# A change to a kernel

A Trainium2 kernel in raw Bass. Each change is traced through the code before it is run; then its result is given, and at the end why.

## The inputs

From the reference program:

~~~python
D_MODEL = 1024
BATCH = 1
SEQ = 1024
DEPTH = 2
CHUNK = 64
HEAD_DIM = 64
RMS_EPS = 1e-6
NEG_INF = -1e30
N_HEADS_A = (D_MODEL // 2) // HEAD_DIM
LEFT_CHUNKS_A = 8
REL_CLIP_A = 256
N_HEADS_B = (D_MODEL // 2) // HEAD_DIM
N_KV_B = max(1, N_HEADS_B // 4)
WINDOW_B = 128
BAND_B = WINDOW_B // CHUNK
T5_BUCKETS = 32
T5_MAX_DIST = 128
D_QA = N_HEADS_A * HEAD_DIM
D_QB = N_HEADS_B * HEAD_DIM
D_KVB = N_KV_B * HEAD_DIM
D_IN_AB = 3 * D_QA + D_QB + 2 * D_KVB
D_AB = D_QA + D_QB
SPLITS_AB = (D_QA, 2 * D_QA, 3 * D_QA, 3 * D_QA + D_QB, 3 * D_QA + D_QB + D_KVB)
GMLP_BLOCK = 128
C_GROUPS = 8
C_WIDTH = D_MODEL
D_FF_DENSE = ((8 * D_MODEL // 3 + 255) // 256) * 256
N_EXPERTS = 8
TOP_K = 2
D_FF_EXPERT = 7 * D_MODEL // 2
kernel_name = "hybrid_chunk_stream_encoder"
_drawn_inputs = setup_inputs
def setup_inputs(seed: int = 0) -> dict:
    key = jax.random.key(seed)
    ks = jax.random.split(key, 24)
    f32 = jnp.float32
    d = D_MODEL
    def nrm(k, shape, scale):
        return jax.random.normal(k, shape, f32) * scale
    def gain(k, n):
        return 1.0 + 0.02 * jax.random.normal(k, (n,), f32)
    return {
        "x": nrm(ks[0], (BATCH, SEQ, d), 1.0),
        "norm1_l0": gain(ks[1], d),
        "w_in_l0": nrm(ks[2], (d, D_IN_AB), d ** -0.5),
        "rel_bias_a_l0": nrm(ks[3], (N_HEADS_A, 2 * REL_CLIP_A + 1), 0.1),
        "sinks_b_l0": nrm(ks[4], (N_HEADS_B,), 0.5),
        "w_out_l0": nrm(ks[5], (D_AB, d), D_AB ** -0.5),
        "norm2_l0": gain(ks[6], d),
        "ffn_gate_l0": nrm(ks[7], (d, D_FF_DENSE), d ** -0.5),
        "ffn_up_l0": nrm(ks[8], (d, D_FF_DENSE), d ** -0.5),
        "ffn_down_l0": nrm(ks[9], (D_FF_DENSE, d), D_FF_DENSE ** -0.5),
        "norm1_l1": gain(ks[10], d),
        "w_in_l1": nrm(ks[11], (d, 2 * C_WIDTH), d ** -0.5),
        "v_norm_l1": gain(ks[12], C_WIDTH),
        "w_spatial_l1": nrm(ks[13], (C_GROUPS, GMLP_BLOCK, GMLP_BLOCK), GMLP_BLOCK ** -0.5),
        "b_spatial_l1": 1.0 + 0.1 * jax.random.normal(ks[14], (C_GROUPS, GMLP_BLOCK), f32),
        "w_out_l1": nrm(ks[15], (C_WIDTH, d), C_WIDTH ** -0.5),
        "norm2_l1": gain(ks[16], d),
        "router_l1": nrm(ks[17], (d, N_EXPERTS), d ** -0.5),
        "exp_gate_l1": nrm(ks[18], (N_EXPERTS, d, D_FF_EXPERT), d ** -0.5),
        "exp_up_l1": nrm(ks[19], (N_EXPERTS, d, D_FF_EXPERT), d ** -0.5),
        "exp_down_l1": nrm(ks[20], (N_EXPERTS, D_FF_EXPERT, d), D_FF_EXPERT ** -0.5),
        "t5_bias": nrm(ks[21], (T5_BUCKETS, N_HEADS_B), 0.1),
        "final_norm": gain(ks[22], d),
    }
def setup_inputs(seed=0):
    import zlib
    import numpy as np
    out = dict(_drawn_inputs(seed))
    spreads = {}
    factors = {'norm1_l0': 4.27,
     'rel_bias_a_l0': 2.74,
     'sinks_b_l0': 8.0,
     'v_norm_l1': 49.698,
     'final_norm': 22.537,
     'norm2_l0': 8.0,
     'norm1_l1': 4.22,
     'b_spatial_l1': 3.507,
     'norm2_l1': 16.334,
     't5_bias': 3.315}
    for name, (base, spread) in spreads.items():
        noise = np.random.default_rng([zlib.crc32(name.encode()), seed]).standard_normal(out[name].shape)
        drawn = base * np.exp(spread * noise) if base else spread * noise
        out[name] = __import__('jax').numpy.asarray(drawn.astype(out[name].dtype))
    for name, factor in factors.items():
        out[name] = (out[name] * factor).astype(out[name].dtype)
    return out
~~~

## The kernel

This version passes the check below. Parts that the changes do not touch are left out, as marked.

~~~python
from contextlib import ExitStack
import numpy as np
import concourse.bass as bass
from concourse import mybir
F32 = mybir.dt.float32
F32R = mybir.dt.float32r
U32 = mybir.dt.uint32
I32 = mybir.dt.int32
ALU = mybir.AluOpType
ACT = mybir.ActivationFunctionType
AX = mybir.AxisListType
P = 128
D = 1024
T = 1024
KD = D // P
HALF = T // 2
NT = T // P
CHUNK = 64
HD = 64
NEG = -1e30
EPS = 1e-6
LEFT_A, LEFT_B = 8, 1
TILES_A = (LEFT_A + 2) * CHUNK // P
TILES_B = 2
REL_CLIP = 256
PAIRS_A = PAIRS_B = 4
F_DENSE = 2816
F_EXP = 3584
NE = 8
NG = 8
CAP = 384
WIDTHS = (240, 256, 272, 288, 304, 336, CAP)
PIECES = -(-T // CAP)
NCAND = PIECES * NE
SLOTS = 2 * T + CAP
def t5_onehot():
    width = P + TILES_B * P - 1
    rel = TILES_B * P - 1 - np.arange(width)
    n = np.abs(rel)
    large = 8 + (np.log(np.maximum(n, 1).astype(np.float32) / np.float32(8))
                 / np.float32(np.log(128 / 8)) * np.float32(8)).astype(np.int32)
    large = np.minimum(large, 15)
    bucket = np.where(rel < 0, 16, 0) + np.where(n < 8, n, large)
    return (bucket[None, :] == np.arange(32)[:, None]).astype(np.float32)
EXT_A = P + TILES_A * P - 1
EXT_B = P + TILES_B * P - 1
def build(nc, io):
    ctx = ExitStack()
    with ctx:
        def sem(name):
            return ctx.enter_context(nc.semaphore(name))
        def sb(name, shape, dt=F32, scope=ctx):
            return scope.enter_context(nc.sbuf_tensor(name, shape, dt))
# ... lines 54 to 64 left out
        ps = ctx.enter_context(nc.psum_tensor("ps", [P, 8 * 512], F32))
        def bank(b, n=512, off=0):
            return ps[:, 512 * b + off:512 * b + off + n]
        scope = ExitStack()
        qh, ql, kh, kl = (sb(n, [P, T], F32R, scope) for n in ("qh", "ql", "kh", "kl"))
        vh, vl = (sb(n, [P, NT, P], F32R, scope) for n in ("vh", "vl"))
        scope.close()
# ... lines 72 to 100 left out
        s1b = ExitStack()
        bias = sb("bias", [P, 2, TILES_A * P], F32, s1b)
        prob = sb("prob", [P, 2, 2, TILES_A * P], F32, s1b)
        pth = sb("pth", [P, 2, TILES_A * P], F32R, s1b)
        ptl = sb("ptl", [P, 2, TILES_A * P], F32R, s1b)
# ... lines 106 to 139 left out
        before = sb("before", [P, NT + 1, NE], F32, s4)
# ... lines 141 to 161 left out
        h_d = nc.dram_tensor("h_d", [P, KD, T], F32)
        xrow_d = nc.dram_tensor("xrow_d", [T, D], F32)
        hrow_d = nc.dram_tensor("hrow_d", [T, D], F32)
        yrow_d = nc.dram_tensor("yrow_d", [SLOTS, D], F32)
        tok_d = nc.dram_tensor("tok_d", [SLOTS, 1], U32)
        extA_d = nc.dram_tensor("extA_d", [8, EXT_A], F32)
        extB_d = nc.dram_tensor("extB_d", [8, EXT_B], F32)
        tabA_d = nc.dram_tensor("tabA_d", [8, P, TILES_A * P], F32)
        tabB_d = nc.dram_tensor("tabB_d", [8, P, TILES_B * P], F32)
# ... lines 171 to 180 left out
        bank_full, pj_hi, pj_lo = sem("bank_full"), sem("pj_hi"), sem("pj_lo")
        bias_in, sink_in, sink_cp = sem("bias_in"), sem("sink_in"), sem("sink_cp")
        sc, ttr, nmax, ex, es, st2, pn = (sem(n) for n in ("sc", "ttr", "nmax", "ex", "es", "st2", "pn"))
        tr, pt_hi, pt_lo, pv, y_a, y_d = (sem(n) for n in ("tr", "pt_hi", "pt_lo", "pv", "y_a", "y_d"))
        sp_hi, sp_lo, h_in, op_mm, op_add = (sem(n) for n in ("sp_hi", "sp_lo", "h_in", "op_mm", "op_add"))
        r_in, r_hi, r_lo, lg_mm, lg_cp, r_own, rk_mm = (sem(n) for n in ("r_in", "r_hi", "r_lo", "lg_mm", "lg_cp", "r_own", "rk_mm"))
# ... lines 187 to 197 left out
        def load_units(sp, src, q, c):
            for j in (2 * c, 2 * c + 1):
                if not (isinstance(q, int) and q == 0):
                    sp.wait_ge(lo_done, 4 * q + j - 3)
                sp.dma_start(wraw[:, j], src[:, j - 2 * c]).then_inc(raw[j], 16)
        def hi_part(act, q, j):
            act.wait_ge(raw[j], 16 * q + 16)
            if not (isinstance(q, int) and q == 0):
                act.wait_ge(unit_used, 4 * q + j - 3)
            act.activation(wh[:, j], wraw[:, j], ACT.Copy).then_inc(hi_done, 1)
        def lo_part(dve, q, j):
            dve.wait_ge(hi_done, 4 * q + j + 1)
            dve.tensor_tensor(wl[:, j], wraw[:, j], wh[:, j].bitcast(F32),
                              ALU.subtract).then_inc(lo_done, 1)
        def product(pe, out, a_hi, a_lo, b_hi, b_lo, first, last):
            pe.matmul(out, a_hi, b_hi, start=first, stop=False)
            pe.matmul(out, a_hi, b_lo, start=False, stop=False)
            return pe.matmul(out, a_lo, b_hi, start=False, stop=last)
        def wtile(w, j, k):
            return w[:, j, k * P:(k + 1) * P]
        def norm_act(act, n, src, half, dst, whole=None):
            cols = slice(half * HALF, half * HALF + HALF)
            for k in range(KD):
                if 8 * n + k - 1 > 0:
                    act.wait_ge(n_squ, 8 * n + k - 1)
                act.activation(sq[:, k % 2], src[:, k, cols], ACT.Square).then_inc(n_sq, 1)
            act.wait_ge(n_squ, 8 * n + 8)
            act.activation(rs[:], bank(7), ACT.Sqrt, bias=epsc[:, 0:1], scale=1.0 / D).then_inc(n_rs, 1)
            for k in range(KD):
                act.wait_ge(n_t, 8 * n + k + 1)
                act.activation(dst(0, k), whole[:, k, cols] if whole else tb[:, k % 2], ACT.Copy).then_inc(n_hi, 1)
        def norm_dve(dve, n, src, half, g, dst, whole=None):
            cols = slice(half * HALF, half * HALF + HALF)
            dve.wait_ge(n_rs, n + 1)
            dve.reciprocal(rstd[:], rs[:]).then_inc(n_rstd, 1)
            dve.wait_ge(n_rstd, n + 1)
            def low(k):
                dve.wait_ge(n_hi, 8 * n + k + 1)
                dve.tensor_tensor(dst(1, k), whole[:, k, cols] if whole else tb[:, k % 2], dst(0, k).bitcast(F32), ALU.subtract).then_inc(n_lo, 1)
            for k in range(KD):
                if 8 * n + k - 1 > 0:
                    dve.wait_ge(n_lo, 8 * n + k - 1)
                dve.scalar_tensor_tensor(whole[:, k, cols] if whole else tb[:, k % 2], src[:, k, cols], gains[:, g, k:k + 1], rstd[:],
                                         ALU.mult, ALU.mult).then_inc(n_t, 1)
                if k >= 1:
                    low(k - 1)
            low(KD - 1)
        def norm_pe(pe, n):
            for k in range(KD):
                pe.wait_ge(n_sq, 8 * n + k + 1)
                pe.matmul(bank(7), ones[:], sq[:, k % 2], start=k == 0, stop=k == KD - 1).then_inc(n_squ, 1)
        def xdst(half):
            return lambda part, k: (xh, xl)[part][:, k, half * HALF:half * HALF + HALF]
        def proj_qk_pe(pe, q, j, b):
            pe.wait_ge(lo_done, 4 * q + j + 1)
            for half in range(2):
                c = slice(half * HALF, half * HALF + HALF)
                for k in range(KD):
                    mm = product(pe, bank(b + half), wtile(wh, j, k), wtile(wl, j, k), xh[:, k, c], xl[:, k, c],
                                 k == 0, k == KD - 1)
                mm.then_inc((bank_full, unit_used)[half], 1)
        def proj_v_pe(pe, q, j, b, units):
            pe.wait_ge(lo_done, 4 * q + j + units)
            for t in range(NT):
                o = bank(b + t // 4, P, P * (t % 4))
                c = slice(t * P, t * P + P)
                for k in range(KD):
                    mm = product(pe, o, xh[:, k, c], xl[:, k, c], wtile(wh, j, k), wtile(wl, j, k),
                                 k == 0, k == KD - 1)
                if t == 3:
                    mm.then_inc(bank_full, 1)
            mm.then_inc(unit_used, units)
        def evac_pairs(hi, lo, b):
            if len(hi.shape) == 3:
                return [(bank(b + g).rearrange("p (a c) -> p a c", c=P), hi[:, 4 * g:4 * g + 4], lo[:, 4 * g:4 * g + 4])
                        for g in range(2)]
            return [(bank(b + g), hi[:, g * HALF:g * HALF + HALF], lo[:, g * HALF:g * HALF + HALF]) for g in range(2)]
        def evac_act(act, m, used, hi, lo, b):
            for g, (src, h_, _) in enumerate(evac_pairs(hi, lo, b)):
                if g == 0:
                    act.wait_ge(bank_full, m + 1)
                else:
                    act.wait_ge(unit_used, used)
                act.activation(h_, src, ACT.Copy).then_inc(pj_hi, 1)
        def evac_dve(dve, e, hi, lo, b):
            for g, (src, h_, l_) in enumerate(evac_pairs(hi, lo, b)):
                dve.wait_ge(pj_hi, e + g + 1)
                dve.tensor_tensor(l_, src, h_.bitcast(F32), ALU.subtract).then_inc(pj_lo, 1)
        Y_OUT = bank(5, 256, 256)
        def tiles_of(t, n):
            return min(t + 1, n)
        def attend_pe(pe, p, e, n):
            def scores(t, h):
                nk = tiles_of(t, n)
                if t >= 1:
                    pe.wait_ge(ttr, 16 * p + 2 * t + h - 1)
                hp = slice(h * HD, h * HD + HD)
                tc = slice(t * P, t * P + P)
                k0 = (t + 1 - nk) * P
                for c0 in range(0, nk * P, 512):
                    w = min(512, nk * P - c0)
                    kc = slice(k0 + c0, k0 + c0 + w)
                    mm = product(pe, bank(2 * h, w, c0), qh[hp, tc], ql[hp, tc], kh[hp, kc], kl[hp, kc], True, True)
                mm.then_inc(sc, 1)
            pe.wait_ge(pj_lo, e)
            scores(0, 0)
            scores(0, 1)
            for t in range(NT):
                nk = tiles_of(t, n)
                if t + 1 < NT:
                    scores(t + 1, 0)
                    scores(t + 1, 1)
                if t >= 1:
                    pe.wait_ge(y_a, 8 * p + t)
                    pe.wait_ge(y_d, 8 * p + t)
                for h in range(2):
                    pe.wait_ge(pn, 16 * p + 2 * t + h + 1)
                    if t >= 1:
                        pe.wait_ge(pt_lo, 16 * p + 2 * t + h - 1)
                    for kk in range(nk):
                        mm = pe.transpose(bank(4 + 2 * h, P, P * kk), prob[:, t % 2, h, kk * P:kk * P + P], ident[:])
                    mm.then_inc(tr, 1)
                pe.wait_ge(pt_lo, 16 * p + 2 * t + 2)
                for kk in range(nk):
                    vt = t + 1 - nk + kk
                    mm = product(pe, Y_OUT, vh[:, vt], vl[:, vt], pth[:, :, kk * P:kk * P + P],
                                 ptl[:, :, kk * P:kk * P + P], kk == 0, kk == nk - 1)
                mm.then_inc(pv, 1)
            pe.wait_ge(ttr, 16 * p + 16)
            pe.wait_ge(pt_lo, 16 * p + 16)
            pe.wait_ge(y_a, 8 * p + 8)
            pe.wait_ge(y_d, 8 * p + 8)
        def attend_dve(dve, p, n, sink):
            def softmax_a(t, h):
                w = tiles_of(t, n) * P
                dve.wait_ge(sc, 16 * p + 2 * t + h + 1)
                if t == 0 and h == 0:
                    dve.wait_ge(bias_in, 16 * p + 16)
                    if sink:
                        dve.wait_ge(sink_cp, p - PAIRS_A + 1)
                if t >= 2:
                    dve.wait_ge(tr, 16 * p + 2 * t + h - 3)
                dve.sem_inc(past, 1)
                dve.tensor_tensor_reduce(prob[:, t % 2, h, 0:w], bank(2 * h, w), bias[:, h, (n * P - w):n * P],
                                         1.0 / 8, sinkp[:, h:h + 1] if sink else -3e38, ALU.add, ALU.max,
                                         stat[:, h, 0:1]).then_inc(ttr, 1)
                dve.wait_ge(ttr, 16 * p + 2 * t + h + 1)
                dve.tensor_scalar(stat[:, h, 1:2], stat[:, h, 0:1], -1.0, None, ALU.mult).then_inc(nmax, 1)
            def softmax_b(t, h):
                w = tiles_of(t, n) * P
                s = 16 * p + 2 * t + h
                dve.wait_ge(ex, s + 1)
                total = stat[:, h, 2:3]
                if sink:
                    dve.tensor_tensor(stat[:, h, 4:5], stat[:, h, 2:3], stat[:, h, 3:4], ALU.add).then_inc(es, 1)
                    dve.wait_ge(es, s - 16 * PAIRS_A + 1)
                    total = stat[:, h, 4:5]
                dve.reciprocal(stat[:, h, 5:6], total).then_inc(st2, 1)
                dve.wait_ge(st2, s + 1)
                dve.tensor_scalar(prob[:, t % 2, h, 0:w], prob[:, t % 2, h, 0:w], stat[:, h, 5:6], None,
                                  ALU.mult).then_inc(pn, 1)
            softmax_a(0, 0)
            softmax_a(0, 1)
            softmax_b(0, 0)
            softmax_b(0, 1)
            for t in range(NT):
                w = tiles_of(t, n) * P
                if t + 1 < NT:
                    softmax_a(t + 1, 0)
                    softmax_a(t + 1, 1)
                for h in range(2):
                    dve.wait_ge(pt_hi, 16 * p + 2 * t + h + 1)
                    dve.tensor_tensor(ptl[:, h, 0:w], bank(4 + 2 * h, w), pth[:, h, 0:w].bitcast(F32),
                                      ALU.subtract).then_inc(pt_lo, 1)
                if t + 1 < NT:
                    softmax_b(t + 1, 0)
                    softmax_b(t + 1, 1)
                dve.wait_ge(pv, 8 * p + t + 1)
                dve.tensor_copy(yT[HD:P, p, t * P:t * P + P], Y_OUT[HD:P, P:2 * P]).then_inc(y_d, 1)
        def attend_act(act, p, n, sink):
            if sink:
                act.activation(sinkp[:], sinks[:, bass.ds(2 * (p - PAIRS_A), 2)], ACT.Copy).then_inc(sink_cp, 1)
                act.wait_ge(sink_cp, p - PAIRS_A + 1)
            def exps(t, h):
                w = tiles_of(t, n) * P
                act.wait_ge(nmax, 16 * p + 2 * t + h + 1)
                if sink:
                    act.activation(stat[:, h, 3:4], sinkp[:, h:h + 1], ACT.Exp, bias=stat[:, h, 1:2])
                act.activation(prob[:, t % 2, h, 0:w], prob[:, t % 2, h, 0:w], ACT.Exp, bias=stat[:, h, 1:2],
                               accum_out=stat[:, h, 2:3]).then_inc(ex, 1)
            exps(0, 0)
            exps(0, 1)
            for t in range(NT):
                w = tiles_of(t, n) * P
                if t + 1 < NT:
                    exps(t + 1, 0)
                    exps(t + 1, 1)
                if t >= 1:
                    act.wait_ge(pv, 8 * p + t)
                for h in range(2):
                    act.wait_ge(tr, 16 * p + 2 * t + h + 1)
                    act.activation(pth[:, h, 0:w], bank(4 + 2 * h, w), ACT.Copy).then_inc(pt_hi, 1)
                act.wait_ge(pv, 8 * p + t + 1)
                act.activation(yT[0:HD, p, t * P:t * P + P], Y_OUT[0:HD, 0:P], ACT.Copy).then_inc(y_a, 1)
        def split_act(act, n):
            if n == 0:
                act.wait_ge(y_a, 64)
                act.wait_ge(y_d, 64)
            else:
                act.wait_ge(z_add, 32)
                act.wait_ge(unit_used, 4 * Q_OUT1)
            for k in range(KD):
                act.activation(xh[:, k], yT[:, k], ACT.Copy).then_inc(sp_hi, 1)
        def split_dve(dve, n):
            for k in range(KD):
                dve.wait_ge(sp_hi, 8 * n + k + 1)
                dve.tensor_tensor(xl[:, k], yT[:, k], xh[:, k].bitcast(F32), ALU.subtract).then_inc(sp_lo, 1)
        def out_proj_pe(pe, q0, n):
            with pe.Fori(0, 2) as i:
                for j in range(4):
                    proj_qk_pe(pe, i + q0, j, 2 * j)
                pe.wait_ge(op_add, 8 * i + (16 * n + 8))
        def out_proj_act(act, q0, n):
            with act.Fori(0, 2) as i:
                for j in range(4):
                    hi_part(act, i + (q0 + 1), j)
        def out_proj_dve(dve, q0, n):
            m0 = (M_OUT0, M_OUT1)[n]
            with dve.Fori(0, 2) as i:
                for j in range(4):
                    for half in range(2):
                        if half == 0:
                            dve.wait_ge(bank_full, 4 * i + (m0 + j + 1))
                        else:
                            dve.wait_ge(unit_used, 4 * i + (4 * q0 + j + 1))
                        o = hT[:, bass.ds(4 * i + j, 1), half * HALF:half * HALF + HALF].rearrange("p a t -> p (a t)")
                        dve.tensor_tensor(o, o, bank(2 * j + half), ALU.add).then_inc(op_add, 1)
                    lo_part(dve, i + (q0 + 1), j)
        def units(eng, q0, phi, n, body, first=0):
            full, rest = divmod(n, 4)
            if full:
                with eng.Fori(0, full) as i:
                    for r in range(4):
                        body(i + (q0 + (phi + r) // 4), (phi + r) % 4, 4 * i + (first + r))
            for r in range(4 * full, n):
                body(q0 + (phi + r) // 4, (phi + r) % 4, first + r)
        def gate_up_pe(pe, q0, phi, nf, n, xs, f0):
            def body(q, j, u):
                par, up = (j - phi) % 4 // 2, (j - phi) % 2
                pe.wait_ge(lo_done, 4 * q + j + 1)
                if up:
                    pe.wait_ge(mul_done, u + f0 + 1)
                else:
                    pe.wait_ge(silu_done, u + f0 + 1)
                for k in range(KD):
                    mm = product(pe, bank(2 * up + par, n), wtile(wh, j, k), wtile(wl, j, k),
                                 xs[0][:, k, 0:n], xs[1][:, k, 0:n], k == 0, k == KD - 1)
                mm.then_inc(unit_used, 1)
            tiles(pe, q0, phi, nf, body)
        def tiles(eng, q0, phi, nf, body):
            with eng.Fori(0, nf // 2) as i:
                for r in range(4):
                    body(i + (q0 + (phi + r) // 4), (phi + r) % 4, 2 * i + r // 2)
        def gate_up_act(act, q0, phi, nf, n, a_hi, f0, buf):
            def body(q, j, f):
                par, up = (j - phi) % 4 // 2, (j - phi) % 2
                if not up:
                    act.wait_ge(unit_used, 4 * q + j + 1)
                    act.wait_ge(act_lo, f + f0 + 1)
                    act.activation(buf[:, par, 0:n], bank(par, n), ACT.Silu).then_inc(silu_done, 1)
                hi_part(act, q + 1, j)
                if up:
                    act.wait_ge(mul_done, f + f0 + 3)
                    o = a_hi[:, bass.ds(f, 1), 0:n].rearrange("p a t -> p (a t)")
                    act.activation(o, buf[:, par, 0:n], ACT.Copy).then_inc(act_hi, 1)
            tiles(act, q0, phi, nf, body)
        def gate_up_dve(dve, q0, phi, nf, n, a_hi, a_lo, f0, buf):
            def body(q, j, f):
                par, up = (j - phi) % 4 // 2, (j - phi) % 2
                if up:
                    dve.wait_ge(silu_done, f + f0 + 3)
                    dve.wait_ge(unit_used, 4 * q + j + 1)
                    dve.tensor_tensor(buf[:, par, 0:n], buf[:, par, 0:n], bank(2 + par, n), ALU.mult).then_inc(mul_done, 1)
                lo_part(dve, q + 1, j)
                if up:
                    dve.wait_ge(act_hi, f + f0 + 1)
                    oh, ol = (a[:, bass.ds(f, 1), 0:n].rearrange("p a t -> p (a t)") for a in (a_hi, a_lo))
                    dve.tensor_tensor(ol, buf[:, par, 0:n], oh.bitcast(F32), ALU.subtract).then_inc(act_lo, 1)
            tiles(dve, q0, phi, nf, body)
        def down_pe(pe, q0, phi, nf, n, a_hi, a_lo, b):
            def body(q, j, u, first=False, last=False):
                pe.wait_ge(lo_done, 4 * q + j + 1)
                for ff in range(2):
                    rh, rl = (a[:, bass.ds(2 * u + ff, 1), 0:n].rearrange("p a t -> p (a t)") for a in (a_hi, a_lo))
                    for d in range(4):
                        c = slice(512 * ff + P * d, 512 * ff + P * d + P)
                        mm = product(pe, bank(b + d, n), wh[:, j, c], wl[:, j, c], rh, rl,
                                     first and ff == 0, last and ff == 1)
                mm.then_inc(unit_used, 1)
            nu = nf // 2
            body(q0, phi, 0, first=True)
            full = (nu - 2) // 4
            units(pe, q0 + (phi + 1) // 4, (phi + 1) % 4, 4 * full, body, first=1)
            for r in range(1 + 4 * full, nu):
                body(q0 + (phi + r) // 4, (phi + r) % 4, r, last=r == nu - 1)
        def feed_act(act, q0, phi, n):
            units(act, q0 + 1, phi, n, lambda q, j, u: hi_part(act, q, j))
        def feed_dve(dve, q0, phi, n):
            units(dve, q0 + 1, phi, n, lambda q, j, u: lo_part(dve, q, j))
        def at(u):
            return divmod(u, 4)
        NF_D = F_DENSE // P
        U_DENSE = 32
        PER_DENSE = 3 * NF_D
        Q_V = (U_DENSE + 2 * PER_DENSE) // 4
        Q_U, Q_OUT1, Q_MOE = Q_V + 2, Q_V + 4, Q_V + 6
        def dense_dst(part, k):
            return (xdh, xdl)[part][:, k]
        def dense_pe(pe):
            for half in range(2):
                u0 = U_DENSE + half * PER_DENSE
                norm_pe(pe, 2 + half)
                pe.wait_ge(n_lo, 8 * (3 + half))
                gate_up_pe(pe, *at(u0), NF_D, HALF, (xdh, xdl), half * NF_D)
                pe.wait_ge(act_lo, (half + 1) * NF_D + 2)
                down_pe(pe, *at(u0 + 2 * NF_D), NF_D, HALF, ah, al, 4)
                down_pe(pe, *at(u0 + 2 * NF_D + NF_D // 2), NF_D, HALF, ah, al, 0)
                pe.wait_ge(y_add, 8 * half + 8)
        def dense_act(act):
            for half in range(2):
                u0 = U_DENSE + half * PER_DENSE
                if half == 0:
                    act.wait_ge(op_add, 16)
                else:
                    act.wait_ge(y_add, 8)
                norm_act(act, 2 + half, hT, half, dense_dst)
                gate_up_act(act, *at(u0), NF_D, HALF, ah, half * NF_D, st)
                feed_act(act, *at(u0 + 2 * NF_D), NF_D)
        def dense_dve(dve):
            for half in range(2):
                u0 = U_DENSE + half * PER_DENSE
                norm_dve(dve, 2 + half, hT, half, 1, dense_dst)
                gate_up_dve(dve, *at(u0), NF_D, HALF, ah, al, half * NF_D, st)
                for part in range(2):
                    u1 = u0 + 2 * NF_D + part * (NF_D // 2)
                    feed_dve(dve, *at(u1), NF_D // 2)
                    dve.wait_ge(unit_used, u1 + NF_D // 2)
                    for d in range(4):
                        o = hT[:, 4 * part + d, half * HALF:half * HALF + HALF]
                        dve.tensor_tensor(o, o, bank((4, 0)[part] + d), ALU.add).then_inc(y_add, 1)
        def mix_pe(pe):
            norm_pe(pe, 4)
            norm_pe(pe, 5)
            pe.wait_ge(n_lo, 48)
            for half in range(2):
                if half == 1:
                    pe.wait_ge(v_gelu, NT)
                for j in range(4):
                    pe.wait_ge(lo_done, 4 * (Q_V + half) + j + 1)
                    for kk in range(2):
                        k = 2 * j + kk
                        for t in range(NT):
                            c = slice(t * P, t * P + P)
                            mm = product(pe, bank(t), xh[:, k, c], xl[:, k, c], wh[:, j, 512 * kk:512 * kk + 512],
                                         wl[:, j, 512 * kk:512 * kk + 512], k == 0, k == KD - 1)
                    mm.then_inc(unit_used, 1)
            pe.wait_ge(v_gelu, 2 * NT)
            pe.wait_ge(ws_lo, 1)
            with pe.Fori(0, 2) as i:
                for j in range(4):
# ... lines 568 to 573 left out
                    for t in range(NT):
                        mm = product(pe, bank(b + 2 + t // 4, P, P * (t % 4)), vgh[:, t], vgl[:, t], wgh, wgl, True, True)
                    mm.then_inc(sv_mm, 1)
                pe.wait_ge(z_add, 16 * i + 16)
            pe.wait_ge(sp_lo, 2 * KD)
            out_proj_pe(pe, Q_OUT1, 1)
        def mix_act(act):
# ... lines 581 to 593 left out
            act.wait_ge(v_stat, 1)
            act.activation(vstat[:, 3], vstat[:, 2], ACT.Sqrt, bias=epsc[:, 0:1], scale=1.0 / D).then_inc(v_root, 1)
            act.wait_ge(v_norm, NT)
            with act.Fori(0, 2) as i:
# ... lines 598 to 611 left out
        def mix_dve(dve):
# ... lines 613 to 621 left out
            for half in range(2):
                feed_dve(dve, Q_V + half, 0, 4)
                for t in range(NT):
                    c = slice(512 * half, 512 * half + 512)
                    dve.wait_ge(v_gelu, NT * half + t + 1)
                    dve.tensor_tensor_reduce(yT[:, t, c], vv[:, t, c], vv[:, t, c], 1.0, 0.0, ALU.mult, ALU.add,
# ... lines 628 to 657 left out
        R_GATE, R_SENT = 6, 7 + NT
        def route_pe(pe):
# ... lines 660 to 663 left out
            for t in range(NT):
                c = slice(t * P, t * P + P)
                for k in range(KD):
                    e = slice(k * NE, k * NE + NE)
                    mm = product(pe, bank(6, NE, t * NE), xh[:, k, c], xl[:, k, c], rwh[:, e], rwl[:, e], k == 0, k == KD - 1)
            mm.then_inc(lg_mm, 1)
            for b in range(32):
                if b >= 4:
                    pe.wait_ge(row_cp, b - 3)
                src = (yT, hT)[b // 16]
                for i in range(4):
                    mm = pe.transpose(bank(b % 4, P, P * i), src[:, 4 * (b % 2) + i, b % 16 // 2 * P:b % 16 // 2 * P + P], ident[:])
                mm.then_inc(tr_mm, 1)
                if b == 8:
                    pe.wait_ge(r_own, R_SENT)
                    pe.matmul(bank(5, NT * NE), below[:], sent[:].rearrange("p t e -> p (t e)"), start=True, stop=False)
                    pe.matmul(bank(5, NT * NE), ones[:], before[:, 0:NT].rearrange("p t e -> p (t e)"), start=False, stop=True)
                    pe.matmul(bank(4, NE), ones[:], before[:, NT], start=True, stop=True).then_inc(rk_mm, 1)
        def route_act(act):
            act.wait_ge(op_add, 32)
# ... lines 684 to 699 left out
        def route_dve(dve):
# ... lines 701 to 705 left out
            def own(ins):
                n[0] += 1
                ins.then_inc(r_own, 1)
                dve.wait_ge(r_own, n[0])
# ... lines 710 to 729 left out
            dve.wait_ge(g_exp, 1)
            own(dve.tensor_scalar(gt[:, 2], gt[:, 1], 1.0, None, ALU.add))
            own(dve.reciprocal(gate[:, 0], gt[:, 2]))
            own(dve.tensor_tensor(gate[:, 1], gt[:, 1], gate[:, 0], ALU.mult))
# ... lines 734 to 745 left out
            for p in range(PIECES):
                tokens_, expert_, first_ = (cand[:, v].rearrange("a (e p) -> a e p", p=PIECES)[:, :, p] for v in (0, 3, 4))
                dve.tensor_scalar(tokens_, place0[0:1, 0], float(-CAP * p), 0.0, ALU.add, ALU.max)
                dve.tensor_copy(expert_, iota8[0:1, 0])
                last = dve.tensor_scalar(first_, place0[0:1, 2], float(CAP * p), None, ALU.add)
            dve.memset(cand[:, 5], 1.0)
            own(last)
            own(dve.tensor_scalar(cand[:, 0], cand[:, 0], float(CAP), None, ALU.min))
            own(dve.tensor_scalar(cand[:, 1], cand[:, 0], 0.0, None, ALU.is_gt))
            own(dve.memset(cand[:, 1, 0:1], 1.0))
            own(dve.tensor_tensor_scan(cand[:, 2], cand[:, 5], cand[:, 1], 0.0, ALU.mult, ALU.add))
# ... lines 757 to 764 left out
        def route_pool(pool):
# ... lines 766 to 773 left out
            pool.iota(iota8[:], [[0, NT], [1, NE]], base=0, channel_multiplier=0,
                      allow_small_or_imprecise_dtypes=True).then_inc(r_cst, 1)
            pool.iota(tokid[:], [[P, NT]], base=0, channel_multiplier=1).then_inc(r_cst, 1)
            pool.iota(icnt[:], [[1, NCAND + 1]], base=1, channel_multiplier=0,
                      allow_small_or_imprecise_dtypes=True).then_inc(r_cst, 1)
            pool.memset(gt[:], 0.0).then_inc(r_cst, 1)
            pool.dma_start(rw[:], io["router"]).then_inc(r_in, 16)
# ... lines 781 to 783 left out
            for t in range(NT):
                for c in range(2):
                    pool.indirect_dma_start(tok_d[:], bass.IndirectOffsetOnAxis(ap=slot[:, c, t:t + 1], axis=0),
                                            tokid[:, t:t + 1], None).then_inc(tok_st, 16)
            pool.wait_ge(tok_st, 16 * 2 * NT)
            for b in range(4):
                pool.wait_ge(row_st[b], 16 * 8)
        def fetch_rows(pool, it, base):
            pool.dma_start(tokl[:], tok_d[bass.ds(base, CAP)].rearrange("(s p) a -> p (s a)", p=P),
                           allow_slow_non_contiguous=True).then_inc(list_in, 16)
            pool.wait_ge(list_in, 16 * it + 16)
            pool.sem_inc(past, 1)
            for s_ in range(CAP // P):
                pool.indirect_dma_start(xg[:, s_], None, xrow_d[:],
                                        bass.IndirectOffsetOnAxis(ap=tokl[:, s_:s_ + 1], axis=0)).then_inc(x_got, 16)
        def turn_x_pe(pe, it):
            pe.wait_ge(x_got, 48 * it + 48)
            for k in range(KD):
                if k >= 4:
                    pe.wait_ge(x_lo, 8 * it + (k - 3))
                for s_ in range(CAP // P):
                    mm = pe.transpose(bank(k % 4, P, P * s_), xg[:, s_, k * P:k * P + P], ident[:])
                mm.then_inc(xt_mm, 1)
        def turn_x_act(act, it):
            for k in range(KD):
                act.wait_ge(xt_mm, 8 * it + (k + 1))
                act.activation(exh[:, k], bank(k % 4, CAP), ACT.Copy).then_inc(x_hi, 1)
        def turn_x_dve(dve, it):
            for k in range(KD):
                dve.wait_ge(x_hi, 8 * it + (k + 1))
                dve.tensor_tensor(exl[:, k], bank(k % 4, CAP), exh[:, k].bitcast(F32), ALU.subtract).then_inc(x_lo, 1)
        NF_E = F_EXP // P
        TURNS_E = 3 * NF_E // 4
# ... lines 817 to 819 left out
        def down_e(half):
            u = 2 * NF_E + half * (NF_E // 2)
            return u // 4, u % 4
        def rows_y_pe(pe, it, half):
            pe.wait_ge(y_cp, 8 * it + (4 * half + 4))
            for s_ in range(CAP // P):
                if half == 1:
                    pe.wait_ge(yst_cp, 6 * it + (s_ + 1))
                for d in range(4):
                    mm = pe.transpose(bank(4 + s_, P, P * d), ybuf[:, d, s_ * P:s_ * P + P], ident[:])
                mm.then_inc(yt_mm, 1)
        def item_pe(pe, it, n):
            q = it * TURNS_E + Q_MOE
# ... lines 833 to 843 left out
        def rows_y_act(act, it, half, n, base):
# ... lines 845 to 849 left out
            act.wait_ge(yst_cp, 6 * it + (3 * half + 3))
            c = slice(512 * half, 512 * half + 512)
            tail = max(0, n - 2 * P)
            dst = yrow_d[bass.ds(base, 2 * P), c].rearrange("(s p) d -> p s d", p=P)
            act.dma_start(dst, yst[:, 0:2]).then_inc(y_st, 16 if tail else 32)
            if tail:
                act.dma_start(yrow_d[bass.ds(base + 2 * P, tail), c], yst[0:tail, 2]).then_inc(y_st, 16)
        Y0 = 16
        def item_act(act, it, n, base):
            q = it * TURNS_E + Q_MOE
            f0 = it * NF_E + F0
            gate_up_act(act, q, 0, NF_E, n, mah, f0, mst)
            d0, d1 = down_e(0), down_e(1)
            feed_act(act, q + d0[0], d0[1], NF_E // 2)
            turn_x_act(act, it + 1)
            rows_y_act(act, it, 0, n, base)
            feed_act(act, q + d1[0], d1[1], NF_E // 2)
            rows_y_act(act, it, 1, n, base)
# ... lines 868 to 881 left out
        def by_width(eng, tokens, item):
            def choose(widths):
                if len(widths) == 1:
                    item(widths[0])
                    return
                with eng.If_lt(eng.to_reg(tokens), widths[0] + 1):
                    item(widths[0])
                with eng.Else():
                    choose(widths[1:])
            choose(WIDTHS)
        def end_pool(pool):
            pool.wait_ge(items_done, 1)
            pool.dma_start(fg[:], io["final_norm"].partition_broadcast(P)).then_inc(f_in, 16)
            for t in range(NT):
                if t >= 2:
                    pool.wait_ge(f_sq, t - 1)
                b = t % 2
                pool.dma_start(hr[:, b], hrow_d[t * P:t * P + P]).then_inc(f_got[b], 16)
                for c, y in ((0, y1), (1, y2)):
                    pool.indirect_dma_start(y[:, b], None, yrow_d[0:2 * T],
                                            bass.IndirectOffsetOnAxis(ap=slot[:, c, t:t + 1], axis=0)).then_inc(f_got[b], 16)
        def end_dve(dve):
            def finish(t):
                b = t % 2
                dve.wait_ge(f_root, t + 1)
                dve.reciprocal(fstat[:, 2, t:t + 1], fstat[:, 1, t:t + 1]).then_inc(f_own, 1)
                dve.wait_ge(f_own, t + 1)
                dve.scalar_tensor_tensor(fo[:, b], fo[:, b], fstat[:, 2, t:t + 1], fg[:], ALU.mult, ALU.mult).then_inc(f_norm, 1)
# ... lines 910 to 921 left out
        def end_act(act):
            for t in range(NT):
                act.wait_ge(f_add, 2 * t + 2)
                act.activation(hr[:, t % 2], fo[:, t % 2], ACT.Square, accum_out=fstat[:, 0, t:t + 1]).then_inc(f_sq, 1)
                act.wait_ge(f_sq, t + 1)
                act.activation(fstat[:, 1, t:t + 1], fstat[:, 0, t:t + 1], ACT.Sqrt, bias=epsc[:, 0:1],
                               scale=1.0 / D).then_inc(f_root, 1)
        def end_sync(sp):
            for t in range(NT):
                sp.wait_ge(f_norm, t + 1)
                sp.dma_start(io["out"][t * P:t * P + P], fo[:, t % 2]).then_inc(f_out[t % 2], 16)
            for b in range(2):
                sp.wait_ge(f_out[b], 16 * NT // 2)
        QB = 4
        QO = 6
        E_B, M_B = 6 * PAIRS_A, 3 * PAIRS_A
# ... lines 938 to 941 left out
        def _(sp):
            w = io["w_main"]
            def src(u):
                return w[bass.ds(u, 2)].rearrange("u p c -> p u c")
            for c in range(2):
                load_units(sp, src(2 * c), 0, c)
# ... lines 948 to 950 left out
            for half in range(2):
                n = PER_DENSE // 2
                q0, c0 = divmod((U_DENSE + half * PER_DENSE) // 2, 2)
                with sp.Fori(0, n // 2) as i:
                    for c in range(2):
                        load_units(sp, src(4 * i + (U_DENSE + 2 * c)), i + (q0 + (c0 + c) // 2), (c0 + c) % 2)
                r = n // 2 * 2
                load_units(sp, src(U_DENSE + 2 * r), q0 + (c0 + r) // 2, (c0 + r) % 2)
            with sp.Fori(0, Q_MOE - Q_V) as i:
                for c in range(2):
                    load_units(sp, src(4 * i + (U_DENSE + PER_DENSE + 2 * c)), i + Q_V, c)
            we = io["w_expert"]
            def src_e(e, i, c):
                return we[bass.ds(e * (3 * NF_E) + 4 * i + 2 * c, 2)].rearrange("u p c -> p u c")
            for c in range(2):
                load_units(sp, src_e(0, 0, c), Q_MOE, c)
# ... lines 967 to 978 left out
        def _(pool):
# ... lines 980 to 996 left out
            pool.wait_ge(tab_ld, 32)
            for tab, q0, k0, n in ((tabA_d, 0, TILES_A * P - CHUNK, CHUNK), (tabA_d, CHUNK, 0, CHUNK),
                                   (tabB_d, 0, TILES_B * P - CHUNK, CHUNK), (tabB_d, 0, 0, CHUNK), (tabB_d, CHUNK, 0, P)):
                pool.dma_start(tab[:, q0:q0 + CHUNK, k0:k0 + n].rearrange("h p m -> p h m"), never[:, :, 0:n]).then_inc(tab_st, 16)
            pool.wait_ge(tab_st, 80)
            pool.wait_ge(n_lo, 16)
            pool.dma_start(sinks[:], io["sinks"].rearrange("(a n) -> a n", a=1).partition_broadcast(P)).then_inc(sink_in, 16)
            pool.dma_start(bias[:], tabA_d[0:2].rearrange("h p m -> p h m")).then_inc(bias_in, 16)
            with pool.Fori(1, PAIRS_A) as i:
                pool.wait_ge(ttr, 16 * i)
                pool.sem_inc(past, 1)
                pool.dma_start(bias[:], tabA_d[bass.ds(2 * i, 2)].rearrange("h p m -> p h m")).then_inc(bias_in, 16)
            with pool.Fori(0, PAIRS_B) as i:
                pool.wait_ge(ttr, 16 * i + 16 * PAIRS_A)
                pool.sem_inc(past, 1)
                pool.dma_start(bias[:, :, 0:TILES_B * P],
                               tabB_d[bass.ds(2 * i, 2)].rearrange("h p m -> p h m")).then_inc(bias_in, 16)
            pool.wait_ge(pv, 64)
# ... lines 1015 to 1037 left out
        def _(pe):
            pe.wait_ge(cst, 4)
            pe.wait_ge(setup_in, 48)
            pe.matmul(bank(6)[0:8, 0:EXT_B], t5s[:], onehot[:], start=True, stop=True).then_inc(t5_mm, 1)
            norm_pe(pe, 0)
            norm_pe(pe, 1)
# ... lines 1044 to 1070 left out
        def _(act):
# ... lines 1072 to 1079 left out
            with act.Fori(0, PAIRS_A) as i:
                evac_act(act, 3 * i, 4 * i + 1, qh, ql, 0)
                hi_part(act, i + 1, 0)
                evac_act(act, 3 * i + 1, 4 * i + 2, kh, kl, 2)
                hi_part(act, i + 1, 1)
                evac_act(act, 3 * i + 2, 4 * i + 4, vh, vl, 4)
# ... lines 1086 to 1088 left out
            with act.Fori(0, PAIRS_B // 2) as g:
                evac_act(act, 4 * g + M_B, 4 * g + 4 * QB + 1, kh, kl, 0)
                hi_part(act, g + QB + 1, 0)
                evac_act(act, 4 * g + M_B + 1, 4 * g + 4 * QB + 2, vh, vl, 4)
                hi_part(act, g + QB + 1, 1)
                evac_act(act, 4 * g + M_B + 2, 4 * g + 4 * QB + 3, qh, ql, 2)
                hi_part(act, g + QB + 1, 2)
                attend_act(act, 2 * g + PAIRS_A, TILES_B, True)
                evac_act(act, 4 * g + M_B + 3, 4 * g + 4 * QB + 4, qh, ql, 2)
                hi_part(act, g + QB + 1, 3)
                attend_act(act, 2 * g + PAIRS_A + 1, TILES_B, True)
            split_act(act, 0)
            out_proj_act(act, QO, 0)
# ... lines 1102 to 1116 left out
        def _(dve):
# ... lines 1118 to 1121 left out
            dve.memset(never[:], 8 * NEG).then_inc(ext_ready, 1)
            dve.tensor_scalar(col8[:], relr[:, 0:1], 8.0, None, ALU.mult).then_inc(tabw, 1)
            dve.wait_ge(tabw, 2)
            far = EXT_A - (P + REL_CLIP)
            dve.tensor_scalar(extA[:, 0:far], extA[:, 0:far], col8[:, 0:1], None, ALU.add).then_inc(ext_ready, 1)
            dve.tensor_scalar(extA[:, far:EXT_A], relr[:, 0:EXT_A - far], 8.0, None, ALU.mult).then_inc(ext_ready, 1)
            dve.wait_ge(t5_mm, 1)
            dve.tensor_scalar(extB[:], bank(6)[0:8, 0:EXT_B], 8.0, None, ALU.mult).then_inc(ext_ready, 1)
            for j in range(4):
                lo_part(dve, 0, j)
# ... lines 1132 to 1134 left out
            with dve.Fori(0, PAIRS_A) as i:
                evac_dve(dve, 6 * i, qh, ql, 0)
                lo_part(dve, i + 1, 0)
                evac_dve(dve, 6 * i + 2, kh, kl, 2)
                lo_part(dve, i + 1, 1)
                evac_dve(dve, 6 * i + 4, vh, vl, 4)
# ... lines 1141 to 1143 left out
            with dve.Fori(0, PAIRS_B // 2) as g:
                evac_dve(dve, 8 * g + E_B, kh, kl, 0)
                lo_part(dve, g + QB + 1, 0)
                evac_dve(dve, 8 * g + E_B + 2, vh, vl, 4)
# ... lines 1148 to 1171 left out
_SHAPE = (1, T, D)
def _pe_tiles(w):
    k, n = w.shape
    return w.reshape(k // P, P, n // P, P).transpose(2, 1, 0, 3).reshape(n // P, P, k)
def _row_units(w, cols):
    k, n = w.shape
    u = 1024 // cols
    return w.reshape(k // (u * P), u, P, n // cols, cols).transpose(3, 0, 2, 1, 4).reshape(-1, P, 1024)
def _expert_units(a):
    out = np.empty((NE, 3 * F_EXP // P, P, 1024), np.float32)
    for e in range(NE):
        n = 2 * F_EXP // P
        out[e, 0:n:2] = _pe_tiles(a["exp_gate_l1"][e])
        out[e, 1:n:2] = _pe_tiles(a["exp_up_l1"][e])
        out[e, n:] = _row_units(a["exp_down_l1"][e], 512)
    return out.reshape(-1, P, 1024)
# ... lines 1188 to 1197 left out
        two = lambda m: np.concatenate([m[:, c], m[:, c]], axis=1)
# ... lines 1199 to 1216 left out
def kernel(**inputs):
    import concourse.bacc as bacc
    from concourse.bass_utils import run_bass_kernel_spmd as run
    nc = bacc.Bacc("TRN2", target_bir_lowering=False, num_devices=1)
    arrays = lay_out(inputs)
    io = {n: nc.dram_tensor("in_" + n, v.shape, mybir.dt.from_np(v.dtype), kind="ExternalInput").ap() for n, v in arrays.items()}
    io["out"] = nc.dram_tensor("out", (T, D), F32, kind="ExternalOutput").ap()
    build(nc, io)
    r = run(nc, [{"in_" + n: v for n, v in arrays.items()}], core_ids=[0])
    return r.results[0]["out"].reshape(_SHAPE)
~~~

## The check

Each version is built for the chip and then run in the instruction-level simulator with its race detector on. The run must end, and the outputs must be finite and agree with the reference within bounds. A version can fail by a data race, a semaphore race, a deadlock, NaN or inf, wrong values, a read of memory that it has not written, or a refusal by the build. The simulator fills memory that was never written with NaN and refuses most reads of bytes that still belong to an earlier tile. The race detector takes semaphore waits and drains, with what follows from them, as order. Queue order serves between TensorE's matmuls and transposes, except in the row-tile case below; on another engine it does not order a compute instruction's write after an earlier compute instruction's read, whatever the distance. It also counts as data races, when nothing orders them, two engines on one PSUM bank and 32-partition quadrant, reads included; two matmuls from different row tiles of one tiling mode into one bank and quadrant; and two Pool instructions in which different Q7 cores both read or both write the same 16 partitions, the cores being counted from each operand's start partition. A wait on an engine's compute instruction covers its earlier compute instructions. Most reads of SBUF or PSUM bytes last written under another tensor's name are refused, padding included.

## Change 1, to the kernel above

~~~diff
--- before.py
+++ after.py
@@ -283,33 +283,36 @@
             for g, (src, h_, l_) in enumerate(evac_pairs(hi, lo, b)):
                 dve.wait_ge(pj_hi, e + g + 1)
                 dve.tensor_tensor(l_, src, h_.bitcast(F32), ALU.subtract).then_inc(pj_lo, 1)
-        Y_OUT = bank(5, 256, 256)
+        Y_OUT = bank(3, 256)
+        def score_out(h, w, c0=0, n=None):
+            at = c0 if h == 0 else c0 + (3 * 512 - w if w > 512 else 2 * 512)
+            return ps[:, at:at + (n or w)]
         def tiles_of(t, n):
             return min(t + 1, n)
         def attend_pe(pe, p, e, n):
-            def scores(t, h):
+            def scores(t):
+                w = tiles_of(t, n) * P
+                if t >= 1:
+                    pe.wait_ge(ttr, 16 * p + 2 * t)
+                tc = slice(t * P, t * P + P)
+                def part(h, c0, m):
+                    hp = slice(h * HD, h * HD + HD)
+                    k0 = (t + 1) * P - w + c0
+                    kc = slice(k0, k0 + m)
+                    return product(pe, score_out(h, w, c0, m), qh[hp, tc], ql[hp, tc], kh[hp, kc], kl[hp, kc], True, True)
+                if w > 512:
+                    part(0, 512, w - 512)
+                    part(1, 0, w - 512)
+                    part(0, 0, 512).then_inc(sc, 1)
+                    part(1, w - 512, 512).then_inc(sc, 1)
+                else:
+                    for h in range(2):
+                        part(h, 0, w).then_inc(sc, 1)
+            pe.wait_ge(pj_lo, e)
+            for t in range(2):
+                scores(t)
+            for t in range(NT):
                 nk = tiles_of(t, n)
-                if t >= 1:
-                    pe.wait_ge(ttr, 16 * p + 2 * t + h - 1)
-                hp = slice(h * HD, h * HD + HD)
-                tc = slice(t * P, t * P + P)
-                k0 = (t + 1 - nk) * P
-                for c0 in range(0, nk * P, 512):
-                    w = min(512, nk * P - c0)
-                    kc = slice(k0 + c0, k0 + c0 + w)
-                    mm = product(pe, bank(2 * h, w, c0), qh[hp, tc], ql[hp, tc], kh[hp, kc], kl[hp, kc], True, True)
-                mm.then_inc(sc, 1)
-            pe.wait_ge(pj_lo, e)
-            scores(0, 0)
-            scores(0, 1)
-            for t in range(NT):
-                nk = tiles_of(t, n)
-                if t + 1 < NT:
-                    scores(t + 1, 0)
-                    scores(t + 1, 1)
-                if t >= 1:
-                    pe.wait_ge(y_a, 8 * p + t)
-                    pe.wait_ge(y_d, 8 * p + t)
                 for h in range(2):
                     pe.wait_ge(pn, 16 * p + 2 * t + h + 1)
                     if t >= 1:
@@ -317,6 +320,11 @@
                     for kk in range(nk):
                         mm = pe.transpose(bank(4 + 2 * h, P, P * kk), prob[:, t % 2, h, kk * P:kk * P + P], ident[:])
                     mm.then_inc(tr, 1)
+                if t + 2 < NT:
+                    scores(t + 2)
+                if t >= 1:
+                    pe.wait_ge(y_a, 8 * p + t)
+                    pe.wait_ge(y_d, 8 * p + t)
                 pe.wait_ge(pt_lo, 16 * p + 2 * t + 2)
                 for kk in range(nk):
                     vt = t + 1 - nk + kk
@@ -338,7 +346,7 @@
                 if t >= 2:
                     dve.wait_ge(tr, 16 * p + 2 * t + h - 3)
                 dve.sem_inc(past, 1)
-                dve.tensor_tensor_reduce(prob[:, t % 2, h, 0:w], bank(2 * h, w), bias[:, h, (n * P - w):n * P],
+                dve.tensor_tensor_reduce(prob[:, t % 2, h, 0:w], score_out(h, w), bias[:, h, (n * P - w):n * P],
                                          1.0 / 8, sinkp[:, h:h + 1] if sink else -3e38, ALU.add, ALU.max,
                                          stat[:, h, 0:1]).then_inc(ttr, 1)
                 dve.wait_ge(ttr, 16 * p + 2 * t + h + 1)
@@ -356,22 +364,22 @@
                 dve.wait_ge(st2, s + 1)
                 dve.tensor_scalar(prob[:, t % 2, h, 0:w], prob[:, t % 2, h, 0:w], stat[:, h, 5:6], None,
                                   ALU.mult).then_inc(pn, 1)
-            softmax_a(0, 0)
-            softmax_a(0, 1)
-            softmax_b(0, 0)
-            softmax_b(0, 1)
+            def both(step, t):
+                step(t, 0)
+                step(t, 1)
+            both(softmax_a, 0)
+            both(softmax_b, 0)
+            both(softmax_a, 1)
             for t in range(NT):
                 w = tiles_of(t, n) * P
-                if t + 1 < NT:
-                    softmax_a(t + 1, 0)
-                    softmax_a(t + 1, 1)
                 for h in range(2):
                     dve.wait_ge(pt_hi, 16 * p + 2 * t + h + 1)
                     dve.tensor_tensor(ptl[:, h, 0:w], bank(4 + 2 * h, w), pth[:, h, 0:w].bitcast(F32),
                                       ALU.subtract).then_inc(pt_lo, 1)
                 if t + 1 < NT:
-                    softmax_b(t + 1, 0)
-                    softmax_b(t + 1, 1)
+                    both(softmax_b, t + 1)
+                if t + 2 < NT:
+                    both(softmax_a, t + 2)
                 dve.wait_ge(pv, 8 * p + t + 1)
                 dve.tensor_copy(yT[HD:P, p, t * P:t * P + P], Y_OUT[HD:P, P:2 * P]).then_inc(y_d, 1)
         def attend_act(act, p, n, sink):
@@ -385,18 +393,19 @@
                     act.activation(stat[:, h, 3:4], sinkp[:, h:h + 1], ACT.Exp, bias=stat[:, h, 1:2])
                 act.activation(prob[:, t % 2, h, 0:w], prob[:, t % 2, h, 0:w], ACT.Exp, bias=stat[:, h, 1:2],
                                accum_out=stat[:, h, 2:3]).then_inc(ex, 1)
-            exps(0, 0)
-            exps(0, 1)
+            for t in range(2):
+                exps(t, 0)
+                exps(t, 1)
             for t in range(NT):
                 w = tiles_of(t, n) * P
-                if t + 1 < NT:
-                    exps(t + 1, 0)
-                    exps(t + 1, 1)
                 if t >= 1:
                     act.wait_ge(pv, 8 * p + t)
                 for h in range(2):
                     act.wait_ge(tr, 16 * p + 2 * t + h + 1)
                     act.activation(pth[:, h, 0:w], bank(4 + 2 * h, w), ACT.Copy).then_inc(pt_hi, 1)
+                if t + 2 < NT:
+                    exps(t + 2, 0)
+                    exps(t + 2, 1)
                 act.wait_ge(pv, 8 * p + t + 1)
                 act.activation(yT[0:HD, p, t * P:t * P + P], Y_OUT[0:HD, 0:P], ACT.Copy).then_inc(y_a, 1)
         def split_act(act, n):
~~~

### Trace

1. Hunks, in order.
- `Y_OUT` moves from bank 5 (columns 256..511) to `bank(3, 256)`. New `score_out`: head 0 at `ps` column c0; head 1 at 1024+c0 when w ≤ 512, at 1536−w+c0 when w > 512.
- `attend_pe.scores(t)` does both heads behind one wait, `ttr ≥ 16p+2t`; it touches `sc` and banks 0..2. The prologue issues t = 0, 1.
- `scores(t+2)` and the `y_a`/`y_d` waits move to after the transposes.
- `softmax_a` reads `score_out(h, w)`.
- DVE order: a(0), b(0), a(1); per trip `ptl`, b(t+1), a(t+2). This touches `stat`, `prob`, `ttr`, `nmax`, `st2`, `pn`.
- ACT: exps(0), exps(1) first; exps(t+2) after the `pth` copies. This touches `stat`, `prob`, `ex`.

2. Widths. `TILES_A = (8+2)*64//128 = 5`, `TILES_B = 2`. For p = 0, w = 128, 256, 384, 512 at t = 0..3 and w = 640 at t = 4..7. The B pairs never exceed w = 256.

3. Score placement, w ≤ 512 (t = 0..3). Head 0 lies in columns 0..w−1, bank 0. Head 1 lies in 1024..1024+w−1, bank 2. The banks differ, and each matmul stays inside one bank.

4. Score placement, w = 640 (t = 4 up to the last trip, t = 7). Head 1's base is 1536−640 = 896.
- `part(0, 512, 128)`: columns 512..639, bank 1.
- `part(1, 0, 128)`: columns 896..1023, bank 1.
- `part(0, 0, 512)`: bank 0.
- `part(1, 128, 512)`: columns 1024..1535, bank 2.
No output crosses a bank. Key ranges at t = 4: k0 = 640−640+c0, so head 1 covers keys 0..127 and 128..639, matching the DVE read of 896..1535. The written-bits are harmless if the first group's three matmuls are complete before the second group's `start=True`, which clears bits and leaves data.

5. Do both heads in bank 1 need an order between them? `hp` is 0:64 for h = 0 and 64:128 for h = 1, so `qh[hp, tc]` and `kh[hp, kc]` start at partitions 0 and 64. The Trainium skill, "TensorE: Matmul & The Clock Gate", states that the row position of a matmul comes from the start partition of its operands. These are therefore two row tiles with K = 64, each writing 128 output partitions, so all four quadrants. The Trainium skill, "PSUM — Partial Sum Buffer", states that different row tiles may not access one bank at once and that software must synchronise them. The check counts this as a data race and denies queue order across row tiles. In `scores`, `part(0, 512, w - 512)` and `part(1, 0, w - 512)` are adjacent: no increment on the first, no wait before the second. The only wait, `ttr ≥ 16p+2t`, precedes both. The earlier code put head h at `bank(2*h, ...)`, banks 0–1 against 2–3. The conflict is met at `scores(4)`, PE trip t = 2 of p = 0, on every schedule.

6. Bank 1, DVE against PE. `softmax_a(4, 0)` waits `sc ≥ 9`, raised by `part(0, 0, 512)`, then reads 0..639. The later `part(1, 128, 512)` writes bank 2 only, so that pair is apart. `scores(5)` waits `ttr ≥ 10`, after both heads' reads of tile 4; the overwrite is ordered.

7. `stat` is indexed by h only. With a(t+1) now one step earlier, is `stat[:, h, 2:3]` rewritten before b(t) reads it? Prologue: exps(1, h) waits `nmax ≥ 3+h`, raised by a(1, h). DVE issues a(1) after b(0), which holds `dve.wait_ge(st2, s + 1)` after the reciprocal, so the read of the total is complete before a(1) issues. Per trip, b(t+1) precedes a(t+2) in the same way. The reverse hazard: a(t+2, h) writes `stat[:, h, 1:2]`, the bias of exps(t+1, h); b(t+1, h) waited `ex ≥ s+1`, which covers that activation and the earlier sink `Exp`. Slot 5 is read by the `pn` multiply of tile t and rewritten by b(t+1) after `ex` ← `nmax` of a(t+1), a later DVE instruction, whose completion covers it.

8. `prob[:, t % 2]`. a(2, h) in trip 0 waits `tr ≥ 4+h−3 = 1+h`, the transposes of tile 0, head h. At the last use, a(7, h) waits `tr ≥ 11+h`, tile 5's transposes, same parity. Those waits order each overwrite after the PE read.

9. Progress, p = 0. PE: scores(0); scores(1) needs `ttr ≥ 2`, given by a(0, 1). DVE b(0) needs `ex` 1, 2 from exps(0). a(1) needs `sc` 3, 4, already issued. ACT blocks on `nmax ≥ 3` until a(1), which needs nothing later from ACT. Trip 0: PE transposes on `pn` 1, 2; scores(2) needs `ttr ≥ 4` from a(1, 1); ACT copies `pth`; DVE writes `ptl` (`pt_lo` 2), then b(1), a(2); ACT exps(2) waits `nmax` 5, 6 from a(2); PE issues PV at `pt_lo ≥ 2`. Trip 5 issues the last scores(7), a(7), exps(7); trip 6 the last b(7). Totals per pair stay 16 for `sc`, `ttr`, `nmax`, `ex`, `pn`. No cycle forms.

10. Moved `y_a`/`y_d` waits. They formerly stood before the transposes, since `Y_OUT` shared bank 5 with head 0's fifth tile. Now the transposes use banks 4–7 and `Y_OUT` is in bank 3, which no score touches (highest column 1535). The waits stand before the PV product that rewrites `Y_OUT`: `y_a, y_d ≥ 8p+t`. ACT reads partitions 0..63 and DVE 64..127, different quadrants. Bank 3 is also evacuated by `evac_dve(..., 2)`; `pe.wait_ge(pj_lo, e)` precedes the attention, but the PE call giving `e` is left out and is not judged. The closing waits `y_a, y_d ≥ 8p+8` are unchanged.

11. `pth`/`ptl` reuse. ACT keeps `pv ≥ 8p+t` before the `pth` copy, and DVE writes `ptl` after `pt_hi`, so PV of tile t−1 has finished reading. Banks 4–7 are rewritten after `pt_lo ≥ 16p+2t+h−1`.

12. Legality. No SBUF growth. The DVE input `ps[:, 896:1536]` spans two banks, fp32, start aligned, one PSUM input; the advanced-details page of the Trainium skill states that trn2 reads several banks in one instruction. All 640 columns are written before the read at `sc ≥ 10`.

13. Weighing. Steps 6–12 close, apart from the unseen value of `e`. Step 5 does not: two row tiles write bank 1 on all quadrants with no semaphore between them, certain from t = 4 of the first pair. The forecast is a data race of the PSUM bank kind.

Verdict before the run: it fails with a data race (chance of passing: 5 in 100).

### Result

The version failed with a data race.

~~~text
PsumBankConflict: PSUM bank conflict (core 0): PE WRITE(ps) and the earlier PE WRITE(ps) both use PSUM bank 1, partitions 0-31, and nothing orders them: the earlier instruction is PE instruction #353 and engine PE is only synchronized with PE instructions through #338. PSUM collision: two Tensor Engine matmuls from different row tiles (stationary operands at SBUF partitions 0 and 64, tiling mode 64x128) write the same PSUM bank quadrant (partitions 0-127 and 0-127) without ordering. The PE array runs different row tiles of one tiling mode concurrently; on trn2 this is NRT error 1004 (PSUM_COLLISION) at 4 or more fp32 columns per matmul and silently wrong sums at 1-2 columns.
Prior Instruction I-1136 :  PE Matmult out=[dt.float32@ps_set+512:[[4096, 128], [1, 128]]] in=[dt.float32r@kh_set+512:[[1024, 64], [1, 128]], dt.float32r@ql_set+512:[[1024, 64], [1, 128]]] start_tensor_calc=False stop_tensor_calc=True tile_size=(64, 128) tile_position=(0, 0) 
Current Instruction I-1137 :  PE Matmult out=[dt.float32@ps_set+896:[[4096, 128], [1, 128]]] in=[dt.float32r@kh_set+65536:[[1024, 64], [1, 128]], dt.float32r@qh_set+66048:[[1024, 64], [1, 128]]] start_tensor_calc=True stop_tensor_calc=False tile_size=(64, 128) tile_position=(64, 0) 
~~~

## Trying a fix

Step 5 found this. Prior I-1136, `tile_position=(0, 0)` at `ps` column 512, is head 0's `part(0, 512, w - 512)`; current I-1137, `tile_position=(64, 0)` at column 896, opens `part(1, 0, w - 512)`. PE #353 needs completion ordered; synchronization reaches only #338. A dedicated semaphore supplies it without releasing `sc`.

~~~diff
--- before.py
+++ after.py
@@ -181,4 +181,5 @@
         bank_full, pj_hi, pj_lo = sem("bank_full"), sem("pj_hi"), sem("pj_lo")
         bias_in, sink_in, sink_cp = sem("bias_in"), sem("sink_in"), sem("sink_cp")
+        sc_tail = sem("sc_tail")
         sc, ttr, nmax, ex, es, st2, pn = (sem(n) for n in ("sc", "ttr", "nmax", "ex", "es", "st2", "pn"))
         tr, pt_hi, pt_lo, pv, y_a, y_d = (sem(n) for n in ("tr", "pt_hi", "pt_lo", "pv", "y_a", "y_d"))
@@ -302,5 +303,6 @@
                     return product(pe, score_out(h, w, c0, m), qh[hp, tc], ql[hp, tc], kh[hp, kc], kl[hp, kc], True, True)
                 if w > 512:
-                    part(0, 512, w - 512)
+                    part(0, 512, w - 512).then_inc(sc_tail, 1)
+                    pe.wait_ge(sc_tail, 4 * p + (t - 3))
                     part(1, 0, w - 512)
                     part(0, 0, 512).then_inc(sc, 1)
~~~

The wait makes head 0's three bank 1 matmuls complete before head 1's begin. Each A pair increments `sc_tail` four times, at t = 4..7, so its target is 4p+t-3; B pairs never enter this branch. The wait needs only the preceding matmul, and DVE still starts after both bank 1 parts. One semaphore and a new register expression add small risk; the unseen value of `e` and faults masked by the early stop carry more. Chance of passing: 88 in 100.

The patched version passed the check.

The run confirms the added order and the changed schedule, from `scores(4)` to the end, in the simulator; the patched version was not run on a chip. The wait cures the fault: the two 128-column products in bank 1 can no longer overlap, and the rest of the change stays.

## Why change 1 failed

Step 5 cites the deciding rule from the page on PSUM: matmuls from different row tiles may not use one bank and quadrant without synchronisation. Before the change, `bank(2 * h, ...)` kept the heads apart: head 0 in banks 0–1, head 1 in banks 2–3.

A chip would be harmed (not run): that page gives error 1004 from 4 fp32 columns per matmul, and these have 128.

The trace in hindsight. Steps 4 and 5 decided it, and both hold: one computes the columns, the other asks for the order. Step 10 left open the call that gives `e`; the patched version passed with `Y_OUT` in bank 3, so no conflict arose there. Its run also went past `scores(4)`, through the schedule of steps 6–9 and 11 and the two-bank read of step 12, and reported nothing. The trace named no second fault, and none appeared.

To carry over. When a change repacks matmul outputs in PSUM, compute the bank of every piece and the start partition of its operands. Two row tiles of one tiling mode that would share one bank and quadrant need separate banks or quadrants, or an order of completion between them, such as a semaphore wait, even at disjoint columns on the same TensorE queue.
